# Gated linear recurrence layer and windowed attention layer, prefill plus decode

A Trainium2 kernel in raw Bass, and a series of changes to it. Each change is traced through the code, then its result is given.

The kernel runs 1024 prefill columns and 8 decode columns through a gated recurrence layer of 8 heads and then a windowed attention layer. Weight blocks rotate through three slots: SP loads `WR`, Pool multiplies by the gain, ACT copies the high part to `WH`, DVE subtracts the rest into `WL`, and PE multiplies in units of 344 columns that DVE takes out of the banks `G`. In the first layer `iteration(h, r)` projects head `h` while the recurrence of head `r = h - 1` runs in groups over the five PSUM banks `R`. The engines are ordered by counting semaphores: `group_done` counts groups PE has finished, and `read_act`, `read_dve` and `st_step` count what has been read back. Round 0 stands before a loop on each compute engine, and the last head's recurrence stands after it.

## The inputs

The reference program's inputs, by name, type and shape:

~~~text
x_prompt: float32 [1, 1024, 1024]
x_sample: float32 [8, 1, 1024]
state_hgrn: float32 [1, 8, 8, 128, 128]
cache_k_win: float32 [8, 128, 2, 64]
cache_v_win: float32 [8, 128, 2, 64]
a_norm: float32 [1, 1024]
a_w_in: float32 [1, 1024, 4096]
a_lb_logits: float32 [1, 1024]
a_gnorm: float32 [1, 128]
a_w_out: float32 [1, 1024, 1024]
kv_norm: float32 [1024]
w_kv: float32 [1024, 256]
b_norm: float32 [1, 1024]
b_w_in: float32 [1, 1024, 2048]
b_sinks: float32 [1, 16]
b_w_out: float32 [1, 1024, 1024]
final_norm: float32 [1024]
~~~

## The kernel

This version passes the check below. Parts that the changes do not touch are left out, as marked.

~~~python
from contextlib import ExitStack
from types import SimpleNamespace
import concourse.bass as bass
from concourse import mybir
D = 1024
P = 128
KT = D // P
SEQ, DEC = 1024, 8
T = SEQ + DEC
NU = 3
TU = T // NU
HEADS = 8
NC = SEQ // P
LEVELS = (64, 32, 16, 8, 4, 2, 1)
NL = len(LEVELS)
HP = 8
EPS = 1e-6
MASKED = -1e30
N_G = 3 * HEADS
N_AO = N_G + HEADS
N_KV = N_AO + KT
N_BQ = N_KV + 2
N_BG = N_BQ + HP
N_BO = N_BG + HP
NBLK = N_BO + KT
GAIN_A, GAIN_O, GAIN_KV, GAIN_B, GAIN_F = range(5)
GROUPS = ([("VT0", "act"), ("VT1", "act"), ("D0", "dve"), ("D1", "dve")]
# ... lines 28 to 30 left out
NGROUP = len(GROUPS)
GINDEX = {name: i for i, (name, _) in enumerate(GROUPS)}
NBANK_R = 5
READS = {e: [n for n, who in GROUPS if who == e] for e in ("act", "dve")}
def build(nc, ctx, ins, outs):
    fp32, fp32r, bf16, u8 = mybir.dt.float32, mybir.dt.float32r, mybir.dt.bfloat16, mybir.dt.uint8
    ALU, ACT = mybir.AluOpType, mybir.ActivationFunctionType
    AX = mybir.AxisListType
    x_d, w_d, gain_d, lbl_d, st_d, lmask_d, ident_d, cs_d, amask_d, smask_d, sink_d, sinks_d, kc_d, vc_d = ins
    y_d, stp_d, sts_d, kwin_d, vwin_d = outs
    h1_d = nc.dram_tensor("h1_spill", [P, KT, T], fp32, kind="Internal").ap()
    sg_d = nc.dram_tensor("gate_spill", [P, HP, T], fp32, kind="Internal").ap()
    base = (nc.sbuf_base + 31) // 32 * 32
    at = [base]
    size = {fp32: 4, fp32r: 4, bf16: 2, u8: 1}
    def sb(name, shape, dt, cursor=at):
        n = size[dt]
        for s in shape[1:]:
            n *= s
        t = nc.alloc_sbuf_tensor_at(name, shape, dt, offset=cursor[0])
        cursor[0] += (n + 31) // 32 * 32
        assert cursor[0] <= nc.sbuf_top, (name, cursor[0])
        return t
    XH, XL = sb("XH", [P, KT, T], fp32r), sb("XL", [P, KT, T], fp32r)
    A = sb("A", [P, KT, T], fp32)
    WR = sb("WR", [P, 3, KT, P], fp32)
    WH, WL = sb("WH", [P, 3, KT, P], fp32r), sb("WL", [P, 3, KT, P], fp32r)
    RB = sb("RB", [P, T], fp32)
    ones = sb("ones", [P, P], fp32)
    ident = sb("ident", [P, P], fp32)
    gain = sb("gain", [P, 5, KT], fp32)
    eps = sb("eps", [P, 1], fp32)
    spare = sb("spare", [P, 1], fp32)
    tick = sb("tick", [P, 1], fp32)
    rest = at[0]
    ra = [rest]
    RAWV, RAWF, RAWQ = (sb(n, [P, T], fp32, ra) for n in ("RAWV", "RAWF", "RAWQ"))
    TA = sb("TA", [P, T], fp32, ra)
    B = sb("B", [P, T], fp32, ra)
    K, Q = sb("K", [P, T], fp32, ra), sb("Q", [P, T], fp32, ra)
    X = [sb(f"X{i}", [P, T], fp32, ra) for i in range(3)]
    QE = sb("QE", [P, NC, P], fp32, ra)
    AT = sb("AT", [P, NC, P], fp32, ra)
    VH = sb("VH", [P, NC, P], fp32, ra)
    ST = sb("ST", [P, NC, P], fp32, ra)
    SS = sb("SS", [P, DEC, P], fp32, ra)
    VS = sb("VS", [P, DEC], fp32, ra)
    DEC_C = sb("DEC_C", [P, NC + DEC], fp32, ra)
# ... lines 79 to 85 left out
    KBH, KBL = sb("KBH", [P, 2, SEQ], fp32r, rb_), sb("KBL", [P, 2, SEQ], fp32r, rb_)
    VPH, VPL = sb("VPH", [P, NC, 192], fp32r, rb_), sb("VPL", [P, NC, 192], fp32r, rb_)
    EV, EV2 = sb("EV", [P, T], fp32, rb_), sb("EV2", [P, T], fp32, rb_)
    RES = [sb(f"RES{i}", [P, T], fp32, rb_) for i in range(2)]
# ... lines 90 to 95 left out
    KSN = sb("KSN", [P, DEC], fp32, rb_)
    rc = [rb_[0]]
    CS = sb("CS", [P, 2, T], fp32, rc)
    VN = sb("VN", [DEC, P], fp32, rc)
    rd = [rb_[0]]
    re_ = [rest]
    SQ = sb("SQ", [P, T], fp32, re_)
    SQA = sb("SQA", [P, T], fp32, re_)
    QNH, QNL = sb("QNH", [P, HP, P], fp32r, rd), sb("QNL", [P, HP, P], fp32r, rd)
    PTH, PTL = sb("PTH", [P, 2, 512], fp32r, rd), sb("PTL", [P, 2, 512], fp32r, rd)
    SP_ = [sb(f"SP{i}", [P, 4, 256], fp32, rd) for i in range(2)]
    rs = [rb_[0]]
    SST = sb("SST", [P, P], fp32, rs)
    SSN = sb("SSN", [P, P + DEC], fp32, rs)
    PST = sb("PST", [P, P], fp32, rs)
    PSN = sb("PSN", [DEC, P], fp32, rs)
    QS = sb("QS", [P, DEC, 2, HP], fp32, rs)
    G = [ctx.enter_context(nc.psum_tensor(f"G{i}", [P, 512], fp32)) for i in range(3)]
    R = [ctx.enter_context(nc.psum_tensor(f"R{i}", [P, 512], fp32)) for i in range(NBANK_R)]
    names = """const_in lbl_diff lbl_exp lb_done head_lb masks_done x_split sq_done sq_used ln_done rb_done
        raw_in0 raw_in1 raw_in2 gained hi_done lo_done unit_done unit_read group_done read_dve read_act
        f_soft b_log k_log k_exp lb_ln k_done b_add b_scan q_soft q_log q_sig q_done vs_done dec_done
        dif_done dif_exp level_done qe_exp qe_done ke_done vd_done ss_in ss_decayed ss_done st_step
        osq_done rn_done head_done stp_out sts_out setup_dve act_link
        g_soft g_log g_sig g_silu g_done
        cut_hi cut_lo res_in0 res_in1 h1_out sq1_done sq1_added sums1_done ln1_done rb1_done
# ... lines 122 to 127 left out
    s = SimpleNamespace(**{n: ctx.enter_context(nc.semaphore(n)) for n in names})
    x_in = [ctx.enter_context(nc.semaphore(f"x_in{k}")) for k in range(KT)]
    raw_in = (s.raw_in0, s.raw_in1, s.raw_in2)
    def lower(ap, h):
        return ap.rearrange("p (n two h) -> p n two h", two=2, h=h)[:, :, 0, :]
    def upper(ap, h):
        return ap.rearrange("p (n two h) -> p n two h", two=2, h=h)[:, :, 1, :]
    def seg(i):
        return slice(i * TU, (i + 1) * TU)
    def half(i):
        return slice(i * 512, (i + 1) * 512)
    def group_value(r, name):
        return r * NGROUP + GINDEX[name] + 1
    def read_value(r, name):
        who = GROUPS[GINDEX[name]][1]
        if who == "state":
            return s.st_step, NC * r + 4 * (int(name[1]) + 1)
        sem = s.read_act if who == "act" else s.read_dve
        return sem, (r + 1) * len(READS[who]) + READS[who].index(name) + 1
    def bank(name):
        return R[GINDEX[name] % NBANK_R]
    def pt_count(q, kb):
        return 2 * q + kb + 1 - min(q, 3) - 1 if q < 4 else 2 * q + kb + 1 - 4
    block = ctx.enter_context(nc.Block())
    @block.sync
    def _(sp):
        def load_weights(n, slot, wait=True):
            if wait:
                sp.wait_ge(s.lo_done, n - 2)
            sp.dma_start(WR[:, slot], w_d[n]).then_inc(raw_in[slot], 16)
        for k in range(KT):
            sp.dma_start(A[:, k, :], x_d[:, k, :]).then_inc(x_in[k], 16)
            if k < 3:
                load_weights(k, k, wait=False)
            if k == 0:
                for t, d in ((ident[:], ident_d), (gain[:], gain_d), (lbw[:, 0], lbl_d),
                             (TA[:, 0:NL * P // 2], lmask_d)):
                    sp.dma_start(t, d).then_inc(s.const_in, 16)
        def states(r, first=False):
            if not first:
                sp.wait_ge(s.sts_out, 16 * r)
                sp.wait_ge(s.group_done, group_value(r - 1, "OS"))
            sp.dma_start(SS[:], st_d[r]).then_inc(s.ss_in, 16)
        def store_states(r):
            sp.wait_ge(s.st_step, NC * (r + 1))
            sp.dma_start(stp_d[r], ST[:, NC - 1, :]).then_inc(s.stp_out, 16)
            sp.wait_ge(s.ss_done, r + 1)
            sp.dma_start(sts_d[r], SS[:]).then_inc(s.sts_out, 16)
# ... lines 176 to 190 left out
        def load_residual(use, src):
            if use >= 2:
                sp.wait_ge(s.unit_read, NU * (N_AO if use < KT else N_BO - KT) + NU * (use - 2) + 3)
            sp.dma_start(RES[use % 2][:], src).then_inc((s.res_in0, s.res_in1)[use % 2], 16)
        sp.wait_ge(s.stp_out, 16 * HEADS)
        sp.wait_ge(s.sts_out, 16 * HEADS)
        sp.wait_ge(s.g_done, HEADS)
# ... lines 198 to 200 left out
            load_weights(n, n % 3)
        for m in range(KT):
            load_residual(m, x_d[:, m, :])
            if m:
                sp.wait_ge(s.unit_read, NU * (N_AO + m))
                sp.dma_start(h1_d[:, m - 1, :], A[:, m - 1, :]).then_inc(s.h1_out, 16)
            load_weights(N_AO + m + 3, (N_AO + m + 3) % 3)
        sp.wait_ge(s.unit_read, NU * N_KV)
        sp.dma_start(h1_d[:, KT - 1, :], A[:, KT - 1, :]).then_inc(s.h1_out, 16)
        load_weights(N_BQ + 1, (N_BQ + 1) % 3)
        sp.wait_ge(s.k_rot, 1)
        sp.dma_start(kwin_d, EV[:, SEQ - P:T]).then_inc(s.k_out, 16)
        sp.wait_ge(s.v_raw, 1)
        sp.dma_start(vwin_d, RES[0][:, SEQ - P:T]).then_inc(s.v_out, 16)
        for n in range(N_BQ + 2, N_BG):
            load_weights(n, n % 3)
        sp.wait_ge(s.vn_done, 1)
        sp.wait_ge(s.v_out, 16)
        sp.dma_start(RES[0][:, 0:SEQ].rearrange("p (b w) -> p b w", b=DEC), kc_d).then_inc(s.cache_in, 16)
        sp.dma_start(RES[1][:, 0:SEQ].rearrange("p (b w) -> p b w", b=DEC), vc_d).then_inc(s.cache_in, 16)
        def store_gate(j):
            sp.wait_ge(s.gate_silu, j + 1)
            sp.dma_start(sg_d[:, j, :], EV2[:]).then_inc(s.sg_out, 16)
# ... lines 224 to 253 left out
    def _(pool):
        def gain_weights(n, slot, kind):
            uses = n // 3 if type(n) is int else None
            pool.wait_ge(raw_in[slot], 16 * (uses + 1) if uses is not None else 16 * (gain_weights.head + 1))
            nc.gpsimd.tensor_tensor(WR[:, slot], WR[:, slot], gain[:, kind, :].unsqueeze(2).broadcast_to([P, KT, P]),
                                    ALU.mult).then_inc(s.gained, 1)
        def difference(r, i, ref, blocks, width):
            nc.gpsimd.tensor_tensor(X[i % 3][:, 0:SEQ].rearrange("p (n w) -> p n w", w=width),
                                    B[:, 0:SEQ].rearrange("p (n w) -> p n w", w=width),
                                    B[:, ref:SEQ:width].unsqueeze(2).broadcast_to([P, blocks, width]),
                                    ALU.subtract).then_inc(s.dif_done, 1)
        def level(r, l):
            if l == 0:
                pool.wait_ge(s.b_scan, r + 1)
                pool.wait_ge(s.group_done, NGROUP * r)
            elif l < 3:
                pool.wait_ge(s.head_done, r)
            else:
                pool.wait_ge(s.group_done, group_value(r, f"L{LEVELS[l - 3]}"))
            h = LEVELS[l]
            difference(r, l, h - 1, SEQ // (2 * h), 2 * h)
        def recurrence(r, slot):
            if slot == 0:
                pool.wait_ge(s.b_log, r + 1)
                nc.gpsimd.tensor_tensor(K[:], B[:], RAWF[:], ALU.subtract).then_inc(s.k_log, 1)
            if slot == 1:
                pool.wait_ge(s.q_sig, r + 1)
                nc.gpsimd.tensor_tensor(Q[:], RAWQ[:], TA[:], ALU.mult).then_inc(s.q_done, 1)
                level(r, 0)
            if slot == 2:
                level(r, 1)
                level(r, 2)
            if slot == 3:
                level(r, 3)
                level(r, 4)
            if slot == 4:
                pool.wait_ge(s.qe_exp, r + 1)
                nc.gpsimd.tensor_tensor(QE[:].rearrange("p c w -> p (c w)"), QE[:].rearrange("p c w -> p (c w)"),
                                        Q[:, 0:SEQ], ALU.mult).then_inc(s.qe_done, 1)
                level(r, 5)
            if slot == 5:
                level(r, 6)
                pool.wait_ge(s.group_done, group_value(r, "L4"))
                difference(r, 7, P - 1, NC, P)
                pool.wait_ge(s.ss_in, 16 * (r + 1))
                pool.wait_ge(s.dec_done, r + 1)
                nc.gpsimd.tensor_tensor(SS[:], SS[:], DEC_C[:, NC:].unsqueeze(2).broadcast_to([P, DEC, P]),
                                        ALU.mult).then_inc(s.ss_decayed, 1)
            if slot == 6:
                pool.wait_ge(s.dif_exp, 8 * r + 8)
                nc.gpsimd.tensor_tensor(X[1][:, 0:SEQ], X[1][:, 0:SEQ], K[:, 0:SEQ], ALU.mult).then_inc(s.ke_done, 1)
            if slot == 7:
                pool.wait_ge(s.group_done, group_value(r, "L1"))
                pool.wait_ge(s.vs_done, r + 1)
                nc.gpsimd.tensor_tensor(X[0][:, 0:SEQ].rearrange("p (b e) -> p b e", b=DEC),
                                        ident[:].unsqueeze(1).broadcast_to([P, DEC, P]),
                                        VS[:].unsqueeze(2).broadcast_to([P, DEC, P]), ALU.mult).then_inc(s.vd_done, 1)
        pool.wait_ge(s.const_in, 16 * 4)
        for n in range(2):
            gain_weights(n, n, GAIN_A)
        def iteration(h, r):
            for slot in range(9):
                if slot % 3 == 0:
                    j = slot // 3
                    gain_weights.head = h if j == 0 else h + 1
                    gain_weights(3 * h + j + 2, (j + 2) % 3, GAIN_A)
                if r is not None:
                    recurrence(r, slot)
        iteration(0, None)
        with pool.Fori(1, HEADS) as h:
            iteration(h, h - 1)
        for slot in range(9):
            if slot % 3 == 0:
                n = N_G + slot // 3 + 2
                gain_weights(n, n % 3, GAIN_A)
            recurrence(HEADS - 1, slot)
        def silu_gate(m):
            pool.wait_ge(s.g_sig, m + 1)
            nc.gpsimd.tensor_tensor(TA[:], TA[:], (RAWV, RAWF)[m % 2][:], ALU.mult).then_inc(s.g_silu, 1)
        silu_gate(0)
        silu_gate(1)
# ... lines 335 to 339 left out
        def gain_of(n):
            return GAIN_O if n < N_KV else GAIN_KV if n < N_BQ else GAIN_B
        def prepare(n):
            if n < N_BO:
                gain_weights(n, n % 3, gain_of(n))
        def add_square(m, base):
            pool.wait_ge(s.sq1_done, base + m + 1)
            if m == 0:
                ins = nc.gpsimd.tensor_copy(SQA[:], SQ[:])
            else:
                pool.wait_ge(s.sq1_added, base + m)
                ins = nc.gpsimd.tensor_tensor(SQA[:], SQA[:], SQ[:], ALU.add)
            ins.then_inc(s.sq1_added, 1)
# ... lines 353 to 364 left out
        for j in range(HP):
            prepare(N_BG + j + 2)
            for p in range(4):
# ... lines 368 to 373 left out
                if p == 2:
                    pool.wait_ge(s.gate_sig, j + 1)
                    nc.gpsimd.tensor_tensor(EV2[:], EV2[:], EV[:], ALU.mult).then_inc(s.gate_silu, 1)
        for m in range(KT):
            add_square(m, KT)
    @block.scalar
    def _(act):
        nc.scalar.preload_act_table_set("natural_log_exp_and_others")
        def high_part(n, slot, first=False):
            act.wait_ge(s.gained, n + 1)
            if not first:
                act.wait_ge(s.unit_done, NU * n - 6)
            nc.scalar.activation(WH[:, slot], WR[:, slot], ACT.Copy).then_inc(s.hi_done, 1)
        def exp_halves(r, l):
            h = LEVELS[l]
            x = X[l % 3][:, 0:SEQ]
            act.wait_ge(s.dif_done, 8 * r + l + 1)
            nc.scalar.activation(lower(x, h), lower(x, h), ACT.Exp, scale=-1.0)
            nc.scalar.activation(upper(x, h), upper(x, h), ACT.Exp).then_inc(s.dif_exp, 1)
        NLINK = 5
        def recurrence(r, slot):
            link = [0]
            def chained(ins, r=r):
                link[0] += 1
                ins.then_inc(s.act_link, 1)
                act.wait_ge(s.act_link, NLINK * r + link[0])
            if slot == 0:
                act.wait_ge(s.unit_read, 9 * r + 6)
                act.wait_ge(s.q_done, r)
                act.wait_ge(s.masks_done, 1)
                chained(nc.scalar.activation(TA[:], RAWF[:], ACT.Abs))
                chained(nc.scalar.activation(TA[:], TA[:], ACT.Exp, scale=-1.0))
                nc.scalar.activation(TA[:], TA[:], ACT.Ln, bias=1.0).then_inc(s.f_soft, 1)
                for i in range(2):
                    act.wait_ge(s.group_done, group_value(r, f"VT{i}"))
                    nc.scalar.activation(VH[:, 4 * i:4 * i + 4].rearrange("p c w -> p (c w)"), bank(f"VT{i}")[:],
                                         ACT.Copy).then_inc(s.read_act, 1)
                act.wait_ge(s.k_log, r + 1)
                nc.scalar.activation(K[:], K[:], ACT.Exp).then_inc(s.k_exp, 1)
                chained(nc.scalar.activation(TA[:], RAWF[:], ACT.Exp, scale=-1.0))
                act.wait_ge(s.head_lb, r + 1)
                nc.scalar.activation(TA[:], TA[:], ACT.Ln, scale=lbh[:, 0:1], bias=1.0).then_inc(s.lb_ln, 1)
            link[0] = 3
            if slot == 1:
# ... lines 418 to 420 left out
                chained(nc.scalar.activation(TA[:], TA[:], ACT.Exp, scale=-1.0))
                nc.scalar.activation(TA[:], TA[:], ACT.Ln, bias=1.0).then_inc(s.q_soft, 1)
                act.wait_ge(s.q_log, r + 1)
                nc.scalar.activation(TA[:], Q[:], ACT.Exp).then_inc(s.q_sig, 1)
                act.wait_ge(s.b_scan, r + 1)
                nc.scalar.activation(DEC_C[:, 0:NC], B[:, P - 1:SEQ:P], ACT.Exp)
# ... lines 427 to 445 left out
            if slot == 8:
# ... lines 447 to 449 left out
                for i in range(NU):
                    act.wait_ge(s.group_done, group_value(r, f"N{i}"))
                    nc.scalar.activation(X[1][:, seg(i)], bank(f"N{i}")[:, 0:TU], ACT.Ln, scale=1.0 / P, bias=eps[:]
                                         ).then_inc(s.read_act, 1)
                sem, value = read_value(r, "N2")
                act.wait_ge(sem, value)
                nc.scalar.activation(X[1][:], X[1][:], ACT.Exp, scale=-0.5).then_inc(s.rn_done, 1)
        act.wait_ge(s.lbl_diff, 1)
        nc.scalar.activation(lbw[:, 1], lbw[:, 1], ACT.Exp).then_inc(s.lbl_exp, 1)
        for k in range(KT):
            act.wait_ge(x_in[k], 16)
            if k >= 3:
                act.wait_ge(s.sq_used, k - 2)
            nc.scalar.activation(X[k % 3][:], A[:, k, :], ACT.Square).then_inc(s.sq_done, 1)
        act.wait_ge(s.setup_dve, 1)
        for n in range(2):
            high_part(n, n, first=True)
        act.wait_ge(s.sq_used, KT)
        for i in range(NU):
            ins = nc.scalar.activation(RB[:, seg(i)], R[i][:, 0:TU], ACT.Ln, scale=1.0 / D, bias=eps[:])
        ins.then_inc(s.ln_done, 1)
        act.wait_ge(s.ln_done, 1)
        nc.scalar.activation(RB[:], RB[:], ACT.Exp, scale=-0.5).then_inc(s.rb_done, 1)
        act.wait_ge(s.rb_done, 1)
        nc.scalar.activation(spare[:, 0:1], RB[:, 0:1], ACT.Copy).then_inc(s.read_act, len(READS["act"]))
        def iteration(h, r):
            for slot in range(9):
                if slot % 3 == 0:
                    j = slot // 3
                    high_part(3 * h + j + 2, (j + 2) % 3, first=(type(h) is int and h == 0 and j == 0))
                if r is not None:
                    recurrence(r, slot)
        iteration(0, None)
        with act.Fori(1, HEADS) as h:
            iteration(h, h - 1)
        for slot in range(9):
            if slot % 3 == 0:
                n = N_G + slot // 3 + 2
                high_part(n, n % 3)
            recurrence(HEADS - 1, slot)
        link = [NLINK * HEADS]
        def chained(ins):
            link[0] += 1
            ins.then_inc(s.act_link, 1)
            act.wait_ge(s.act_link, link[0])
        def silu_gate(m):
# ... lines 496 to 500 left out
            chained(nc.scalar.activation(TA[:], TA[:], ACT.Exp, scale=-1.0))
            nc.scalar.activation(TA[:], TA[:], ACT.Ln, bias=1.0).then_inc(s.g_soft, 1)
            act.wait_ge(s.g_log, m + 1)
            nc.scalar.activation(TA[:], TA[:], ACT.Exp).then_inc(s.g_sig, 1)
        silu_gate(0)
        silu_gate(1)
# ... lines 507 to 520 left out
        def cut(k, stage):
            nc.scalar.activation(XH[:, k, :], A[:, k, :], ACT.Copy).then_inc(s.cut_hi, 1)
        def square(m, n, base):
            act.wait_ge(s.unit_read, NU * n + 3)
            if base + m:
                act.wait_ge(s.sq1_added, base + m)
            nc.scalar.activation(SQ[:], A[:, m, :], ACT.Square).then_inc(s.sq1_done, 1)
# ... lines 528 to 563 left out
        def cut_queries(nb):
            if nb:
                act.wait_ge(s.sc_done, 8 * nb)
            nc.scalar.activation(QNH[:], A[:, :, nb * P:(nb + 1) * P], ACT.Copy).then_inc(s.qn_high, 1)
# ... lines 568 to 575 left out
        def turned_high(q):
            for kb in range(1 if q < 4 else 0, 2):
                act.wait_ge(s.pt_done, pt_count(q, kb))
                if q:
                    act.wait_ge(s.pv_done, q)
                nc.scalar.activation(PTH[:, kb, :], R[2 + kb][:], ACT.Copy).then_inc(s.pth_done, 1)
        def take_output(q):
            nb, p = divmod(q, 4)
            act.wait_ge(s.pv_done, q + 1)
            nc.scalar.activation(A[:, 2 * p:2 * p + 2, nb * P:(nb + 1) * P],
                                 R[4][:, 0:2 * P].rearrange("p (j w) -> p j w", j=2), ACT.Copy).then_inc(s.o_read, 1)
# ... lines 587 to 627 left out
    def _(dve):
        def rest_part(n, slot):
            dve.wait_ge(s.hi_done, n + 1)
            nc.vector.tensor_tensor(WL[:, slot], WR[:, slot], WH[:, slot].bitcast(fp32), ALU.subtract
                                    ).then_inc(s.lo_done, 1)
        def evacuate(u, i, dst):
            dve.wait_ge(s.unit_done, u + 1)
            nc.vector.tensor_tensor(dst[:, seg(i)], G[i][:, 0:TU], RB[:, seg(i)], ALU.mult).then_inc(s.unit_read, 1)
        def merge(r, name, out, mask, data):
            dve.wait_ge(s.group_done, group_value(r, name))
            sem, value = read_value(r, name)
            dve.wait_ge(sem, value - 1)
            nc.vector.memset(tick[:], 0.0)
            nc.vector.copy_predicated(out, mask, data).then_inc(s.read_dve, 1)
        def merge_diagonal(r, i):
            merge(r, f"D{i}", AT[:, 4 * i:4 * i + 4], imask[:].unsqueeze(1).broadcast_to([P, 4, P]),
                  bank(f"D{i}")[:].rearrange("p (c w) -> p c w", c=4))
        def merge_level(r, l):
            h = LEVELS[l]
            nb = P // (2 * h)
            merge(r, f"L{h}", AT[:].rearrange("p c (n two h) -> p c n two h", two=2, h=h)[:, :, :, 1, :],
                  lmask[:, l, :].rearrange("p (n h) -> p n h", h=h).unsqueeze(1).broadcast_to([P, NC, nb, h]),
                  bank(f"L{h}")[:].rearrange("p (c n h) -> p c n h", c=NC, h=h))
# ... lines 651 to 653 left out
            dve.wait_ge(s.dif_exp, 8 * r + l + 1)
            nc.vector.tensor_tensor(lower(x, h), lower(x, h), lower(K[:, 0:SEQ], h), ALU.mult)
            nc.vector.tensor_tensor(upper(x, h), upper(x, h), upper(Q[:, 0:SEQ], h), ALU.mult
                                    ).then_inc(s.level_done, 1)
        def recurrence_make(r, slot):
            if slot == 0:
                dve.wait_ge(s.lb_ln, r)
                nc.vector.tensor_copy(lbh[:], lb2[:, r, :]).then_inc(s.head_lb, 1)
                dve.wait_ge(s.unit_read, 9 * r + 3)
                dve.wait_ge(s.vd_done, r)
                nc.vector.tensor_copy(VS[:], RAWV[:, SEQ:T]).then_inc(s.vs_done, 1)
                dve.wait_ge(s.f_soft, r + 1)
                dve.wait_ge(s.unit_read, 9 * r + 6)
                nc.vector.scalar_tensor_tensor(B[:], RAWF[:], 0.0, TA[:], ALU.min, ALU.subtract).then_inc(s.b_log, 1)
                dve.wait_ge(s.k_exp, r + 1)
                dve.wait_ge(s.head_lb, r + 1)
                nc.vector.tensor_scalar(K[:], K[:], lbh[:, 1:2], None, ALU.mult).then_inc(s.k_done, 1)
                dve.wait_ge(s.lb_ln, r + 1)
                dve.wait_ge(s.b_log, r + 1)
                nc.vector.tensor_tensor(B[:], B[:], TA[:], ALU.add).then_inc(s.b_add, 1)
                dve.wait_ge(s.b_add, r + 1)
                nc.vector.tensor_tensor_scan(B[:], carry[:], B[:], 0.0, ALU.mult, ALU.add).then_inc(s.b_scan, 1)
            if slot == 1:
                dve.wait_ge(s.q_soft, r + 1)
                dve.wait_ge(s.unit_read, 9 * r + 9)
                nc.vector.scalar_tensor_tensor(Q[:], RAWQ[:], 0.0, TA[:], ALU.min, ALU.subtract).then_inc(s.q_log, 1)
            if slot == 2:
                dve.wait_ge(s.k_done, r + 1)
                dve.wait_ge(s.q_done, r + 1)
                decayed(r, 0)
                decayed(r, 1)
            if slot == 3:
                decayed(r, 2)
            if slot == 4:
                decayed(r, 3)
                decayed(r, 4)
            if slot == 5:
                decayed(r, 5)
            if slot == 6:
                decayed(r, 6)
        def recurrence_read(r, slot):
# ... lines 695 to 708 left out
            if slot == 8:
                for i in range(2):
                    dve.wait_ge(s.group_done, group_value(r, f"VB{i}"))
                    nc.vector.tensor_tensor(X[1][:, half(i)].rearrange("p (b e) -> p b e", b=4),
                                            bank(f"VB{i}")[:].rearrange("p (b e) -> p b e", b=4),
                                            K[:, SEQ + 4 * i:SEQ + 4 * i + 4].unsqueeze(2).broadcast_to([P, 4, P]),
                                            ALU.mult).then_inc(s.read_dve, 1)
                dve.wait_ge(*read_value(r, "VB1"))
                dve.wait_ge(s.ss_decayed, r + 1)
                nc.vector.tensor_tensor(SS[:], SS[:], X[1][:, 0:SEQ].rearrange("p (b e) -> p b e", b=DEC), ALU.add
                                        ).then_inc(s.ss_done, 1)
                dve.wait_ge(s.stp_out, 16 * r)
                for c in range(NC):
                    ps = bank(f"S{c // 4}")[:, (c % 4) * P:(c % 4 + 1) * P]
                    if c % 4 == 0:
                        dve.wait_ge(s.group_done, group_value(r, f"S{c // 4}"))
                    if c == 0:
                        ins = nc.vector.tensor_copy(ST[:, 0, :], ps)
# ... lines 727 to 731 left out
        def finish_head(r):
            for name, cols in (("O0", half(0)), ("O1", half(1)), ("OS", slice(SEQ, T))):
                dve.wait_ge(s.group_done, group_value(r, name))
                nc.vector.tensor_copy(X[2][:, cols], bank(name)[:, 0:cols.stop - cols.start]).then_inc(s.read_dve, 1)
            dve.wait_ge(s.rn_done, r + 1)
            nc.vector.tensor_tensor(A[:, r, :], X[2][:], X[1][:], ALU.mult).then_inc(s.head_done, 1)
        nc.vector.memset(ones[:], 1.0)
        nc.vector.memset(eps[:], EPS).then_inc(s.setup_dve, 1)
        nc.vector.memset(carry[:], 1.0).then_inc(s.setup_dve, 1)
        dve.wait_ge(s.setup_dve, 2)
        nc.vector.memset(carry[:, 0:SEQ:P], 0.0)
        nc.vector.memset(carry[:, SEQ:T], 0.0).then_inc(s.setup_dve, 1)
        dve.wait_ge(s.setup_dve, 3)
        nc.vector.memset(AT[:], 0.0).then_inc(s.read_dve, len(READS["dve"]))
        dve.wait_ge(s.const_in, 16 * 4)
        nc.vector.tensor_tensor(lbw[:, 1], lbw[:, 0], lbw[:, 0], ALU.subtract).then_inc(s.lbl_diff, 1)
        nc.vector.tensor_copy(imask[:], ident[:])
        nc.vector.tensor_copy(lmask[:].rearrange("p l w -> p (l w)"), TA[:, 0:NL * P // 2]).then_inc(s.masks_done, 1)
        dve.wait_ge(s.lbl_exp, 1)
        nc.vector.reciprocal(lbw[:, 2], lbw[:, 1]).then_inc(s.lb_done, 1)
        dve.wait_ge(s.lb_done, 1)
        nc.vector.tensor_tensor(lbw[:, 3], lbw[:, 1], lbw[:, 2], ALU.mult).then_inc(s.lb_done, 1)
        dve.wait_ge(s.lb_done, 2)
        nc.vector.tensor_tensor(lb2[:, :, 0], lbw[:, 3], lbw[:, 3], ALU.subtract).then_inc(s.lb_done, 1)
        dve.wait_ge(s.lb_done, 3)
        nc.vector.tensor_scalar(lb2[:, :, 1], lb2[:, :, 0], -1.0, 1.0, ALU.mult, ALU.add).then_inc(s.lb_done, 1)
        dve.wait_ge(s.lb_done, 4)
        for n in range(2):
            rest_part(n, n)
        for k in range(KT):
            dve.wait_ge(x_in[k], 16)
            nc.vector.tensor_copy(XH[:, k, :], A[:, k, :]).then_inc(s.x_split, 1)
            dve.wait_ge(s.x_split, 2 * k + 1)
            nc.vector.tensor_tensor(XL[:, k, :], A[:, k, :], XH[:, k, :].bitcast(fp32), ALU.subtract
                                    ).then_inc(s.x_split, 1)
        dve.wait_ge(s.rb_done, 1)
        dve.wait_ge(s.masks_done, 1)
        def iteration(h, r):
            for slot in range(9):
                j, i = divmod(slot, 3)
                if i == 0:
                    rest_part(3 * h + j + 2, (j + 2) % 3)
                if r is not None:
                    recurrence_make(r, slot)
                evacuate(9 * h + slot, i, (RAWV, RAWF, RAWQ)[j])
                if r is not None:
                    recurrence_read(r, slot)
            if r is not None:
                finish_head(r)
        iteration(0, None)
        with dve.Fori(1, HEADS) as h:
            iteration(h, h - 1)
        def gate_raw(m):
            return (RAWV, RAWF)[m % 2]
        def silu_gate_log(m):
            dve.wait_ge(s.g_soft, m + 1)
            nc.vector.scalar_tensor_tensor(TA[:], gate_raw(m)[:], 0.0, TA[:], ALU.min, ALU.subtract
                                           ).then_inc(s.g_log, 1)
        def silu_gate_apply(m):
            dve.wait_ge(s.g_silu, m + 1)
            nc.vector.tensor_tensor(A[:, m, :], A[:, m, :], TA[:], ALU.mult).then_inc(s.g_done, 1)
        for slot in range(9):
            m, i = divmod(slot, 3)
# ... lines 795 to 800 left out
        finish_head(HEADS - 1)
        dve.wait_ge(s.head_done, HEADS)
        silu_gate_log(0)
        silu_gate_apply(0)
# ... lines 805 to 818 left out
        def chained(ins):
            small_link[0] += 1
            ins.then_inc(s.dve_small, 1)
            dve.wait_ge(s.dve_small, small_link[0])
        def prepare(n):
            if n < NBLK:
                rest_part(n, n % 3)
        def cut(k, stage):
            dve.wait_ge(s.cut_hi, KT * stage + k + 1)
            nc.vector.tensor_tensor(XL[:, k, :], A[:, k, :], XH[:, k, :].bitcast(fp32), ALU.subtract
                                    ).then_inc(s.cut_lo, 1)
# ... lines 830 to 835 left out
        SWAP = [*range(8, 16), *range(0, 8), *range(16, 32)]
        def rotate_swap():
            nc.vector.stream_shuffle(EV2[:], EV[:], SWAP).then_inc(s.q_shuffled, 1)
# ... lines 839 to 954 left out
        def denominators(q):
            sm = small[:, q % 2]
            dve.wait_ge(s.p_exp, q + 1)
            chained(nc.vector.tensor_tensor(sm[:, 3, :], sm[:, 3, :], sm[:, 4, :], ALU.add))
            nc.vector.reciprocal(sm[:, 5, :], sm[:, 3, :]).then_inc(s.rd_done, 1)
        def turned_rest(q):
            for kb in range(1 if q < 4 else 0, 2):
                dve.wait_ge(s.pth_done, pt_count(q, kb))
                nc.vector.tensor_tensor(PTL[:, kb, :], R[2 + kb][:], PTH[:, kb, :].bitcast(fp32), ALU.subtract
                                        ).then_inc(s.pt_read, 1)
# ... lines 965 to 997 left out
    def _(pe):
# ... lines 999 to 1019 left out
        def transposed(r, name, src, i):
            b = open_group(r, name)
            for c in range(4):
                ins = nc.tensor.transpose(b[:, c * P:(c + 1) * P], src[:, (4 * i + c) * P:(4 * i + c + 1) * P], ident[:])
            ins.then_inc(s.group_done, 1)
        def level(r, l):
            h = LEVELS[l]
            pe.wait_ge(s.level_done, NL * r + l + 1)
            b = open_group(r, f"L{h}")
            for c in range(NC):
                x = X[l % 3][:, c * P:(c + 1) * P]
                ins = nc.tensor.matmul(b[:, c * 64:(c + 1) * 64].rearrange("p (n h) -> p n h", h=h), x, upper(x, h),
                                       start=True, stop=True)
            ins.then_inc(s.group_done, 1)
        def recurrence(r, slot):
            if slot == 2:
                pe.wait_ge(s.k_done, r + 1)
                pe.wait_ge(s.q_done, r + 1)
                for i in range(2):
                    b = open_group(r, f"D{i}")
                    for c in range(4):
                        cols = slice((4 * i + c) * P, (4 * i + c + 1) * P)
                        ins = nc.tensor.matmul(b[:, c * P:(c + 1) * P], K[:, cols], Q[:, cols], start=True, stop=True)
                    ins.then_inc(s.group_done, 1)
                level(r, 0)
            if slot == 3:
                level(r, 1)
                level(r, 2)
            if slot == 4:
                level(r, 3)
            if slot == 5:
                level(r, 4)
                level(r, 5)
            if slot == 6:
                level(r, 6)
            if slot == 7:
                pe.wait_ge(s.ke_done, r + 1)
                for i in range(2):
                    transposed(r, f"T{i}", X[1], i)
            if slot == 8:
                pe.wait_ge(s.vd_done, r + 1)
                for i in range(2):
                    b = open_group(r, f"VB{i}")
                    nc.tensor.matmul(b[:], ones[:], X[0][:, half(i)], start=True, stop=True
                                     ).then_inc(s.group_done, 1)
                for i in range(2):
                    pe.wait_ge(*read_value(r, f"T{i}"))
                    b = open_group(r, f"S{i}")
                    for c in range(4):
                        ins = nc.tensor.matmul(b[:, c * P:(c + 1) * P], X[2][:, (4 * i + c) * P:(4 * i + c + 1) * P],
                                               VH[:, 4 * i + c, :], start=True, stop=True)
                    ins.then_inc(s.group_done, 1)
        def finish_head(r):
            pe.wait_ge(*read_value(r, "L1"))
            pe.wait_ge(s.qe_done, r + 1)
            for i in range(2):
                b = open_group(r, f"O{i}")
                for c in range(4 * i, 4 * i + 4):
                    cols = b[:, (c % 4) * P:(c % 4 + 1) * P]
                    ins = nc.tensor.matmul(cols, VH[:, c, :], AT[:, c, :], start=True, stop=(c == 0))
                    if c:
                        pe.wait_ge(s.st_step, NC * r + c)
                        ins = nc.tensor.matmul(cols, ST[:, c - 1, :], QE[:, c, :], start=False, stop=True)
                ins.then_inc(s.group_done, 1)
            pe.wait_ge(s.ss_done, r + 1)
            b = open_group(r, "OS")
            for n in range(DEC):
                ins = nc.tensor.matmul(b[:, n:n + 1], SS[:, n, :], Q[:, SEQ + n:SEQ + n + 1], start=True, stop=True)
            ins.then_inc(s.group_done, 1)
            pe.wait_ge(s.osq_done, r + 1)
            for i in range(NU):
                b = open_group(r, f"N{i}")
                nc.tensor.matmul(b[:, 0:TU], ones[:], X[0][:, seg(i)], start=True, stop=True).then_inc(s.group_done, 1)
        pe.wait_ge(s.setup_dve, 1)
        for k in range(KT):
            pe.wait_ge(s.sq_done, k + 1)
            for i in range(NU):
                ins = nc.tensor.matmul(R[i][:, 0:TU], ones[:], X[k % 3][:, seg(i)], start=(k == 0), stop=(k == KT - 1))
            ins.then_inc(s.sq_used, 1)
        def iteration(h, r):
            if r is not None:
                pe.wait_ge(s.unit_read, 9 * r + 3)
                for i in range(2):
                    transposed(r, f"VT{i}", RAWV, i)
            for slot in range(9):
                j, i = divmod(slot, 3)
                zero = type(h) is int and h == 0
                unit(3 * h + j, j, i, first=zero and j == 0, split=s.x_split if zero and slot == 0 else None)
                if r is not None:
                    recurrence(r, slot)
            if r is not None:
                finish_head(r)
        iteration(0, None)
        with pe.Fori(1, HEADS) as h:
            iteration(h, h - 1)
        pe.wait_ge(s.unit_read, NU * N_G - 6)
        for i in range(2):
            transposed(HEADS - 1, f"VT{i}", RAWV, i)
        for slot in range(9):
            m, i = divmod(slot, 3)
# ... lines 1120 to 1137 left out
        def block_units(n):
            for i in range(NU):
                unit(n, n % 3, i)
        def sums(base):
            pe.wait_ge(s.sq1_added, base + KT)
            for i in range(NU):
                ins = nc.tensor.matmul(R[i][:, 0:TU], ones[:], SQA[:, seg(i)], start=True, stop=True)
            ins.then_inc(s.sums1_done, 1)
# ... lines 1146 to 1234 left out
def kernel(**inputs):
# ... lines 1236 to 1240 left out
    def features_first(a):
        return a.reshape(KT, P, -1).transpose(1, 0, 2)
# ... lines 1243 to 1245 left out
    def blocks(w):
        return w.reshape(KT, P, -1, P).transpose(2, 1, 0, 3)
# ... lines 1248 to 1250 left out
                        blocks(wb[:, :D][:, qcols]), blocks(wb[:, D:][:, qcols]),
                        blocks(v["b_w_out"][0][qcols, :])], 0)
    fcol = lambda g: g.reshape(KT, P).T
    gains = np.stack([fcol(v["a_norm"][0]), np.broadcast_to(v["a_gnorm"][0][:, None], (P, KT)), fcol(v["kv_norm"]),
                      fcol(v["b_norm"][0]), fcol(v["final_norm"])], 1)
    tok = np.arange(P)
    lmask = np.zeros((P, NL, P // 2), f)
    for l, h in enumerate(LEVELS):
        n = np.repeat(np.arange(P // (2 * h)), h)
        lmask[:, l, :] = (tok[:, None] // (2 * h) == n[None]) & (tok[:, None] % (2 * h) < h)
    pos = np.concatenate([np.arange(SEQ), np.full(DEC, 4096)]).astype(f)
    inv = (f(1.0) / np.power(f(500000.0), np.arange(8, dtype=f) * f(2.0) / f(16.0), dtype=f)).astype(f)
    ang = (pos[None, :] * inv[:, None]).astype(f).astype(np.float64)
# ... lines 1264 to 1268 left out
    rel = tok[:, None] + P - np.arange(2 * P)[None, :]
    amask = np.where((rel >= 0) & (rel <= P), 0.0, MASKED).astype(f)
    smask = np.where(tok[:, None] // 16 == np.arange(DEC)[None, :], 0.0, MASKED).astype(f)
    sk = v["b_sinks"][0][pair]
    arrays = {
        "x": features_first(x), "w": w, "gains": gains, "lbl": v["a_lb_logits"][0].reshape(HEADS, P).T,
        "states": v["state_hgrn"][0].transpose(1, 2, 0, 3), "lmask": lmask.reshape(P, -1),
        "ident": np.eye(P, dtype=f), "cs": cs, "amask": amask, "smask": smask,
        "sink": np.broadcast_to(sk, (P, 16)), "sinks": np.tile(v["b_sinks"][0], DEC)[:, None],
        "kc": v["cache_k_win"].transpose(2, 3, 0, 1).reshape(P, DEC, P),
        "vc": v["cache_v_win"].transpose(1, 0, 2, 3).reshape(P, DEC, P),
    }
    arrays = {k: np.ascontiguousarray(a) for k, a in arrays.items()}
# ... lines 1282 to 1284 left out
    ins = [nc.dram_tensor(k, a.shape, mybir.dt.from_np(a.dtype), kind="ExternalInput").ap() for k, a in arrays.items()]
    out = [nc.dram_tensor(k, sh, mybir.dt.float32, kind="ExternalOutput").ap() for k, sh in outs.items()]
# ... lines 1287 to 1294 left out
~~~

## The check

Each version is built for the chip and then run in the instruction-level simulator with its race detector on. The run must end, and the outputs must be finite and agree with the reference within bounds. A version can fail by a data race (a PSUM bank conflict among them), a semaphore race, a deadlock, NaN or inf, wrong values, a read of memory that it has not written, or a refusal by the build. The simulator fills memory that was never written with NaN and refuses most reads of bytes that still belong to an earlier tile.

## Change 1, to the kernel above

~~~diff
--- before.py
+++ after.py
@@ -36,7 +36,7 @@
     fp32, fp32r, bf16, u8 = mybir.dt.float32, mybir.dt.float32r, mybir.dt.bfloat16, mybir.dt.uint8
     ALU, ACT = mybir.AluOpType, mybir.ActivationFunctionType
     AX = mybir.AxisListType
-    x_d, w_d, gain_d, lbl_d, st_d, lmask_d, ident_d, cs_d, amask_d, smask_d, sink_d, sinks_d, kc_d, vc_d = ins
+    x_d, w_d, gain_d, lbl_d, st_d, lmask_d, imask_d, ident_d, cs_d, amask_d, smask_d, sink_d, sinks_d, kc_d, vc_d = ins
     y_d, stp_d, sts_d, kwin_d, vwin_d = outs
     h1_d = nc.dram_tensor("h1_spill", [P, KT, T], fp32, kind="Internal").ap()
     sg_d = nc.dram_tensor("gate_spill", [P, HP, T], fp32, kind="Internal").ap()
@@ -61,7 +61,6 @@
     gain = sb("gain", [P, 5, KT], fp32)
     eps = sb("eps", [P, 1], fp32)
     spare = sb("spare", [P, 1], fp32)
-    tick = sb("tick", [P, 1], fp32)
     rest = at[0]
     ra = [rest]
     RAWV, RAWF, RAWQ = (sb(n, [P, T], fp32, ra) for n in ("RAWV", "RAWF", "RAWQ"))
@@ -112,7 +111,7 @@
     QS = sb("QS", [P, DEC, 2, HP], fp32, rs)
     G = [ctx.enter_context(nc.psum_tensor(f"G{i}", [P, 512], fp32)) for i in range(3)]
     R = [ctx.enter_context(nc.psum_tensor(f"R{i}", [P, 512], fp32)) for i in range(NBANK_R)]
-    names = """const_in lbl_diff lbl_exp lb_done head_lb masks_done x_split sq_done sq_used ln_done rb_done
+    names = """const_in lbl_diff lbl_exp lb_done head_lb x_split sq_done sq_used ln_done rb_done
         raw_in0 raw_in1 raw_in2 gained hi_done lo_done unit_done unit_read group_done read_dve read_act
         f_soft b_log k_log k_exp lb_ln k_done b_add b_scan q_soft q_log q_sig q_done vs_done dec_done
         dif_done dif_exp level_done qe_exp qe_done ke_done vd_done ss_in ss_decayed ss_done st_step
@@ -160,9 +159,8 @@
             if k < 3:
                 load_weights(k, k, wait=False)
             if k == 0:
-                for t, d in ((ident[:], ident_d), (gain[:], gain_d), (lbw[:, 0], lbl_d),
-                             (TA[:, 0:NL * P // 2], lmask_d)):
-                    sp.dma_start(t, d).then_inc(s.const_in, 16)
+                for t, d in ((ident, ident_d), (gain, gain_d), (lbw[:, 0], lbl_d), (lmask, lmask_d), (imask, imask_d)):
+                    sp.dma_start(t[:], d).then_inc(s.const_in, 16)
         def states(r, first=False):
             if not first:
                 sp.wait_ge(s.sts_out, 16 * r)
@@ -308,7 +306,7 @@
                 nc.gpsimd.tensor_tensor(X[0][:, 0:SEQ].rearrange("p (b e) -> p b e", b=DEC),
                                         ident[:].unsqueeze(1).broadcast_to([P, DEC, P]),
                                         VS[:].unsqueeze(2).broadcast_to([P, DEC, P]), ALU.mult).then_inc(s.vd_done, 1)
-        pool.wait_ge(s.const_in, 16 * 4)
+        pool.wait_ge(s.const_in, 16 * 5)
         for n in range(2):
             gain_weights(n, n, GAIN_A)
         def iteration(h, r):
@@ -400,7 +398,6 @@
             if slot == 0:
                 act.wait_ge(s.unit_read, 9 * r + 6)
                 act.wait_ge(s.q_done, r)
-                act.wait_ge(s.masks_done, 1)
                 chained(nc.scalar.activation(TA[:], RAWF[:], ACT.Abs))
                 chained(nc.scalar.activation(TA[:], TA[:], ACT.Exp, scale=-1.0))
                 nc.scalar.activation(TA[:], TA[:], ACT.Ln, bias=1.0).then_inc(s.f_soft, 1)
@@ -637,7 +634,7 @@
             dve.wait_ge(s.group_done, group_value(r, name))
             sem, value = read_value(r, name)
             dve.wait_ge(sem, value - 1)
-            nc.vector.memset(tick[:], 0.0)
+            dve.wait_ge(s.const_in, 16 * 5)
             nc.vector.copy_predicated(out, mask, data).then_inc(s.read_dve, 1)
         def merge_diagonal(r, i):
             merge(r, f"D{i}", AT[:, 4 * i:4 * i + 4], imask[:].unsqueeze(1).broadcast_to([P, 4, P]),
@@ -743,10 +740,8 @@
         nc.vector.memset(carry[:, SEQ:T], 0.0).then_inc(s.setup_dve, 1)
         dve.wait_ge(s.setup_dve, 3)
         nc.vector.memset(AT[:], 0.0).then_inc(s.read_dve, len(READS["dve"]))
-        dve.wait_ge(s.const_in, 16 * 4)
+        dve.wait_ge(s.const_in, 16 * 5)
         nc.vector.tensor_tensor(lbw[:, 1], lbw[:, 0], lbw[:, 0], ALU.subtract).then_inc(s.lbl_diff, 1)
-        nc.vector.tensor_copy(imask[:], ident[:])
-        nc.vector.tensor_copy(lmask[:].rearrange("p l w -> p (l w)"), TA[:, 0:NL * P // 2]).then_inc(s.masks_done, 1)
         dve.wait_ge(s.lbl_exp, 1)
         nc.vector.reciprocal(lbw[:, 2], lbw[:, 1]).then_inc(s.lb_done, 1)
         dve.wait_ge(s.lb_done, 1)
@@ -765,7 +760,6 @@
             nc.vector.tensor_tensor(XL[:, k, :], A[:, k, :], XH[:, k, :].bitcast(fp32), ALU.subtract
                                     ).then_inc(s.x_split, 1)
         dve.wait_ge(s.rb_done, 1)
-        dve.wait_ge(s.masks_done, 1)
         def iteration(h, r):
             for slot in range(9):
                 j, i = divmod(slot, 3)
@@ -1254,7 +1248,7 @@
     gains = np.stack([fcol(v["a_norm"][0]), np.broadcast_to(v["a_gnorm"][0][:, None], (P, KT)), fcol(v["kv_norm"]),
                       fcol(v["b_norm"][0]), fcol(v["final_norm"])], 1)
     tok = np.arange(P)
-    lmask = np.zeros((P, NL, P // 2), f)
+    lmask = np.zeros((P, NL, P // 2), np.uint8)
     for l, h in enumerate(LEVELS):
         n = np.repeat(np.arange(P // (2 * h)), h)
         lmask[:, l, :] = (tok[:, None] // (2 * h) == n[None]) & (tok[:, None] % (2 * h) < h)
@@ -1272,7 +1266,7 @@
     sk = v["b_sinks"][0][pair]
     arrays = {
         "x": features_first(x), "w": w, "gains": gains, "lbl": v["a_lb_logits"][0].reshape(HEADS, P).T,
-        "states": v["state_hgrn"][0].transpose(1, 2, 0, 3), "lmask": lmask.reshape(P, -1),
+        "states": v["state_hgrn"][0].transpose(1, 2, 0, 3), "lmask": lmask, "imask": np.eye(P, dtype=np.uint8),
         "ident": np.eye(P, dtype=f), "cs": cs, "amask": amask, "smask": smask,
         "sink": np.broadcast_to(sk, (P, 16)), "sinks": np.tile(v["b_sinks"][0], DEC)[:, None],
         "kc": v["cache_k_win"].transpose(2, 3, 0, 1).reshape(P, DEC, P),
~~~

The masks now arrive as uint8 by DMA into `lmask` and `imask`, replacing the DVE conversions, and `masks_done` and the `tick` memset are removed. Two things are to be checked: whether every `copy_predicated` in `merge` is ordered after both mask loads by `const_in` at `16 * 5`, and whether all accesses to `TA` and `AT` stay ordered without `masks_done` and the `tick` memset.

SP's loop now has five entries, and each adds 16 to `const_in`, 80 in all. The Trainium skill ("DMA: Bandwidth & Descriptors") says that only the full count shows that the data has landed, also where transfers share a semaphore. DVE waits for `16 * 5` before `lbl_diff`, and `merge` waits for it again directly before `copy_predicated`, so both masks are in SBUF by then. The host order `lmask`, `imask`, `ident` matches the unpacking of `ins`, and both mask arrays are uint8.

`TA` loses its setup writer, the DMA, and its setup reader, the `lmask` copy. Its first printed access is now ACT's `ACT.Abs`, so `masks_done` has nothing left to order.

The memset of `AT` adds `len(READS["dve"])` to `read_dve`. For D0, index 0 at r = 0, `value - 1` is exactly that number, and every later merge waits for the DVE reads before it. `tick` had no reader and its memset raised no semaphore, so `AT` stays ordered.

Verdict: it passes the check.

Result: the version passed the check.

## Change 2, to the kernel above

~~~diff
--- before.py
+++ after.py
@@ -144,6 +144,9 @@
             return s.st_step, NC * r + 4 * (int(name[1]) + 1)
         sem = s.read_act if who == "act" else s.read_dve
         return sem, (r + 1) * len(READS[who]) + READS[who].index(name) + 1
+    def later(eng, sem, value):
+        if type(value) is not int or value > 0:
+            eng.wait_ge(sem, value)
     def bank(name):
         return R[GINDEX[name] % NBANK_R]
     def pt_count(q, kb):
@@ -265,9 +268,9 @@
         def level(r, l):
             if l == 0:
                 pool.wait_ge(s.b_scan, r + 1)
-                pool.wait_ge(s.group_done, NGROUP * r)
+                later(pool, s.group_done, NGROUP * r)
             elif l < 3:
-                pool.wait_ge(s.head_done, r)
+                later(pool, s.head_done, r)
             else:
                 pool.wait_ge(s.group_done, group_value(r, f"L{LEVELS[l - 3]}"))
             h = LEVELS[l]
@@ -320,7 +323,8 @@
                 if r is not None:
                     recurrence(r, slot)
         iteration(0, None)
-        with pool.Fori(1, HEADS) as h:
+        iteration(1, 0)
+        with pool.Fori(2, HEADS) as h:
             iteration(h, h - 1)
         for slot in range(9):
             if slot % 3 == 0:
@@ -399,7 +403,7 @@
                 act.wait_ge(s.act_link, NLINK * r + link[0])
             if slot == 0:
                 act.wait_ge(s.unit_read, 9 * r + 6)
-                act.wait_ge(s.q_done, r)
+                later(act, s.q_done, r)
                 act.wait_ge(s.masks_done, 1)
                 chained(nc.scalar.activation(TA[:], RAWF[:], ACT.Abs))
                 chained(nc.scalar.activation(TA[:], TA[:], ACT.Exp, scale=-1.0))
@@ -657,10 +661,10 @@
                                     ).then_inc(s.level_done, 1)
         def recurrence_make(r, slot):
             if slot == 0:
-                dve.wait_ge(s.lb_ln, r)
+                later(dve, s.lb_ln, r)
                 nc.vector.tensor_copy(lbh[:], lb2[:, r, :]).then_inc(s.head_lb, 1)
                 dve.wait_ge(s.unit_read, 9 * r + 3)
-                dve.wait_ge(s.vd_done, r)
+                later(dve, s.vd_done, r)
                 nc.vector.tensor_copy(VS[:], RAWV[:, SEQ:T]).then_inc(s.vs_done, 1)
                 dve.wait_ge(s.f_soft, r + 1)
                 dve.wait_ge(s.unit_read, 9 * r + 6)
@@ -717,7 +721,7 @@
                 dve.wait_ge(s.ss_decayed, r + 1)
                 nc.vector.tensor_tensor(SS[:], SS[:], X[1][:, 0:SEQ].rearrange("p (b e) -> p b e", b=DEC), ALU.add
                                         ).then_inc(s.ss_done, 1)
-                dve.wait_ge(s.stp_out, 16 * r)
+                later(dve, s.stp_out, 16 * r)
                 for c in range(NC):
                     ps = bank(f"S{c // 4}")[:, (c % 4) * P:(c % 4 + 1) * P]
                     if c % 4 == 0:
@@ -779,7 +783,8 @@
             if r is not None:
                 finish_head(r)
         iteration(0, None)
-        with dve.Fori(1, HEADS) as h:
+        iteration(1, 0)
+        with dve.Fori(2, HEADS) as h:
             iteration(h, h - 1)
         def gate_raw(m):
             return (RAWV, RAWF)[m % 2]
@@ -1110,7 +1115,8 @@
             if r is not None:
                 finish_head(r)
         iteration(0, None)
-        with pe.Fori(1, HEADS) as h:
+        iteration(1, 0)
+        with pe.Fori(2, HEADS) as h:
             iteration(h, h - 1)
         pe.wait_ge(s.unit_read, NU * N_G - 6)
         for i in range(2):
~~~

Pool, DVE and PE run `iteration(1, 0)` unrolled before a loop from 2, and `later` drops certain waits whose target is a plain zero. Two things are to be checked: whether every remaining wait built from integer `r = 0`, including those in `open_group`, has a valid target, and whether the unrolled rounds keep the semaphore counts that ACT's `Fori(1, HEADS)` expects.

With `r` the int 0, the targets that `later` drops are `NGROUP * r`, `r` and `16 * r`, all 0. Printed waits that stay are positive: `9 * r + 3` is 3, `b_scan` and `f_soft` want 1, `NC * r + c` starts at 1. `finish_head` ends a head with O1, OS, N0, N1, N2, five groups for five banks, all read by DVE or ACT. For these `read_value(-1, name)` is an index plus 1, at least 1, and setup credits `read_dve` and `read_act` with one full round. A loop from 1 computes the same targets on its first pass.

Each changed engine runs rounds 0 and 1 and six passes, 8 iterations in all. PE's `zero` needs `h == 0`, so round 1 is not treated as first. Pool's `raw_in` targets for blocks 5, 6, 7 are 32, 48, 48 in either form. ACT's first pass wants `gained` at 6, which is 2 from setup, 3 from round 0 and 1 from round 1. The Trainium skill ("Trainium Architecture — The Big Picture") gives every engine its own program counter, so unequal loop bounds need not match.

Verdict: it passes the check.

Result: the version passed the check.

## Change 3, to the kernel above

~~~diff
--- before.py
+++ after.py
@@ -765,7 +765,6 @@
             nc.vector.tensor_tensor(XL[:, k, :], A[:, k, :], XH[:, k, :].bitcast(fp32), ALU.subtract
                                     ).then_inc(s.x_split, 1)
         dve.wait_ge(s.rb_done, 1)
-        dve.wait_ge(s.masks_done, 1)
         def iteration(h, r):
             for slot in range(9):
                 j, i = divmod(slot, 3)
~~~

DVE no longer waits for `masks_done` before its iterations; the increment of `masks_done` and ACT's wait on it remain. Two things are to be checked: whether the DVE writes of `imask` and `lmask` are complete, through other DVE waits such as those on `lb_done`, before `copy_predicated` reads them, and whether ACT overwrites `TA` only after the `lmask` copy has read it.

DVE copies `imask`, then `lmask`, whose completion raises `masks_done` to 1. After that come waits on `lb_done` at 1, 2, 3 and 4, each met by a later DVE instruction. The Trainium skill ("VectorE: DVE Perf Modes") states that one intervening Vector instruction removes the stale read after a write, and many lie between these copies and the first `copy_predicated`.

A semaphore path exists as well. At r = 0 ACT waits for `masks_done` before `ACT.Abs`, and its `Ln` behind that raises `f_soft`. DVE waits for `f_soft` at 1 before it writes `B`, and `k_done` comes from DVE after that wait. PE opens D0 only after `k_done` at 1, and `merge` waits for D0's `group_done`. So `copy_predicated` follows `masks_done` without the removed wait.

`TA` is filled by SP's load, 448 columns, and read by the `lmask` copy after `const_in` reaches 64. ACT's first write of `TA` is that `ACT.Abs`, directly behind `act.wait_ge(s.masks_done, 1)`. The removed wait held DVE, not ACT, so `TA` is overwritten only after it has been read.

Verdict: it passes the check.

Result: the version passed the check.
